# A change to a kernel

A Trainium2 kernel in raw Bass. Each change is traced through the code before it is run; then its result is given, and at the end why.

## The inputs

From the reference program:

~~~python
D_MODEL = 1024
BATCH = 1
SEQ = 512
DEPTH = 2
GRID_W = 64
CTX_LEN = 256
N_MIXERS = 4
HEAD_DIM = 64
ROPE_THETA = 10000.0
Q_BLOCK = 128
NORM_EPS = 1e-6
NEG_INF = -1e30
DA_HEADS = D_MODEL // (2 * HEAD_DIM)
DA_V_DIM = 2 * HEAD_DIM
SWA_HEADS = D_MODEL // HEAD_DIM
SWA_KV_HEADS = 4
SWA_WINDOW = 128
GA_HEADS = D_MODEL // HEAD_DIM
GA_KV_HEADS = 4
NA_HEADS = D_MODEL // HEAD_DIM
NA_ROWS = 8
NA_COLS = 16
N_GROUPS = 4
EXPERTS_PER_GROUP = 8
N_EXPERTS = N_GROUPS * EXPERTS_PER_GROUP
TOP_K = 2
D_EXPERT = D_MODEL // 2
MOE_BLOCK = 128
DEPTH_2 = 1
N_MIX_HEADS = D_MODEL // HEAD_DIM
HEADS_PER_MIXER = N_MIX_HEADS // 4
GROUP_WIDTH = HEADS_PER_MIXER * HEAD_DIM
MOBA_BLOCK = 256
MOBA_TOPK = 3
MLA_Q_RANK = D_MODEL // 4
MLA_KV_RANK = D_MODEL // 8
MLA_NOPE = HEAD_DIM
MLA_ROPE = HEAD_DIM // 2
MLA_V = HEAD_DIM
DILATED_BRANCHES = ((128, 1), (512, 4), (2048, 16))
SWA_KV_HEADS_2 = 2
SWA_KV_WIDTH = SWA_KV_HEADS_2 * HEAD_DIM
D_FF = 4 * D_MODEL
EPS = 1e-6
NEG = -1e30
def setup_inputs(seed=0):
    out = dict(first_inputs(seed))
    for name, value in second_inputs(seed + 1).items():
        if name != "x":
            out[name + "_2"] = value
    return out
def setup_inputs(seed=0):
    import zlib
    import numpy as np
    out = dict(_drawn_inputs(seed))
    spreads = {}
    factors = {'norm1_g': 5.55,
     'norm2_g': 3.397,
     'a_subln_g': 3.884,
     'b_sink': 8.0,
     'moe_router_g_b': 4.532,
     'moe_router_e_b': 7.262,
     'attn_norm_g_2': 2.968,
     'moba_q_g_2': 8.0,
     'moba_k_g_2': 8.0,
     'mla_qlat_g_2': 8.0,
     'mla_kvlat_g_2': 6.88,
     'mla_q_g_2': 8.0,
     'mla_k_g_2': 8.0,
     'dil_q_g_2': 8.0,
     'dil_k_g_2': 8.0,
     'swa_q_g_2': 8.0,
     'swa_k_g_2': 8.0,
     'group_out_g_2': 3.757,
     'mlp_norm_g_2': 3.669,
     'swa_sinks_2': 64.0}
    for name, (base, spread) in spreads.items():
        noise = np.random.default_rng([zlib.crc32(name.encode()), seed]).standard_normal(out[name].shape)
        drawn = base * np.exp(spread * noise) if base else spread * noise
        out[name] = jnp.asarray(drawn.astype(out[name].dtype))
    for name, factor in factors.items():
        out[name] = (out[name] * factor).astype(out[name].dtype)
    return out
~~~

## The kernel

This version passes the check below. Parts that the changes do not touch are left out, as marked.

~~~python
import math
from contextlib import ExitStack
import numpy as np
import concourse.bass as bass
from concourse import mybir
F32 = mybir.dt.float32
I32 = mybir.dt.int32
ALU = mybir.AluOpType
ACT = mybir.ActivationFunctionType
AX = mybir.AxisListType
P = 128
D = 1024
KD = D // P
SEQ, CTX = 512, 256
TX, TC = SEQ // P, CTX // P
NT = TX + TC
# ... lines 17 to 19 left out
NCHUNK = 512
EPS = 1e-6
NEG = -1e30
LAYERS = 2
NE, NG, EPG = 32, 4, 8
FE = 512
TB = 64
# ... lines 27 to 37 left out
def constants():
# ... lines 39 to 65 left out
    out["before"] = np.triu(np.ones((P, P), f), 1)
    out["ones"] = np.ones((P, P), f)
    place = np.arange(TB)
    octet, group = (place & 3) + (place >> 5 << 2), place >> 2 & 7
# ... lines 70 to 127 left out
def rope_heads(dve, nc, link, out, src, tmp, cos, sin, half):
    heads, width = src.shape[1], src.shape[2]
    pairs = width // (2 * half)
    link(nc.vector.tensor_tensor(out, src, middle(cos, heads), ALU.mult))
    for side in range(2):
        for a in range(pairs):
            lo, other = (2 * a + side) * half, (2 * a + 1 - side) * half
            op = nc.vector.tensor_tensor(tmp[:, :, lo:lo + half], src[:, :, other:other + half],
                                         middle(sin[:, lo:lo + half], heads), ALU.mult)
            if (side, a) != (1, pairs - 1):
                op.then_inc(link.sem, 1)
                link.n += 1
            else:
# ... lines 141 to 146 stand in the diff
    kind = lambda c, t: "value" if c >= 4 else "rope" if t >= TC else "plain"
    turned = [i for i, (c, t) in enumerate(items) if c < 4]
    groups, width = MOD_GROUPS, 4 * NCHUNK
    slices = [(g, k) for g in range(groups) for k in range(KD)]
    later = len(slices) - KD
    due = [max(0, later * (i - 3) // (len(items) - 4)) for i in range(len(items))]
# ... lines 153 to 158 stand in the diff
    with Phase(nc, "qkv0") as ph:
        vec = ph.sb("vec", [P, 2, KD])
        expn, whole, rest = (ph.sb(x, [P, 2, KD]) for x in ("expn", "whole", "rest"))
        act_v = ph.sb("act", [P, KD, 32])
        mod_w = ph.sb("mod_w", [P, ring, width])
# ... lines 164 to 174 left out
        x_hat, sq = v[:, 0:2, :], v[:, 2:4, :]
        quarter = lambda u: slice(u * P, (u + 1) * P)
        hat_bank = lambda j: acc[j % 4][:] if j < 8 else tp[j % 2][:].rearrange("p q n -> p (q n)")
        acc = [ph.ps(f"acc{i}", [P, NCHUNK]) for i in range(4)]
        tp = [ph.ps(f"tp{i}", [P, 4, P]) for i in range(2)]
# ... lines 180 to 186 stand in the diff
        x_in = [ph.sem(f"x_in{t}") for t in range(NT // 2)]
        w_in = [ph.sem(f"w_in{i}") for i in range(2 * w_ring)]
        bias_in = [ph.sem(f"bias_in{i}") for i in range(2)]
        block = ph.block()
        room = [x[:].rearrange("p c n -> p (c n)") for x in (q_t, k_t)]
        part_slice = lambda z: (mod_w[:, z % ring, :] if z >= 6 else
                                room[z // 3][:, z % 3 * width:(z % 3 + 1) * width]).rearrange(
                                    "p (k n) -> p k n", k=KD)
        @block.sync
        def _(sp):
            w_view = e["a_w_qkv"][0].rearrange("(k p) n -> p k n", p=P)
# ... lines 198 to 214 stand in the diff
                for j in range(4):
                    n0 = g % 3 * width + j * NCHUNK
                    if g == 0:
                        rows = e["mod_b"][0, j // 2 * D:(j // 2 + 1) * D].rearrange(
                            "(u a n) -> a u n", u=4, a=2)[j % 2]
# ... lines 220 to 222 left out
                    sp.dma_start(bias[32 * j:32 * j + 2, g % 2, :],
                                 e["mod_b"][g // 3, n0:n0 + NCHUNK].partition_broadcast(2)).then_inc(
                                     bias_in[g % 2], 16)
            def load_chunk(c):
                if c >= w_ring:
                    sp.wait_ge(s["mm_done"], NT * (c - w_ring + 1))
                for half in range(2):
                    load_half(c, half)
            def load_half(c, half):
                ks = slice(4 * half, 4 * half + 4)
                sp.dma_start(w[:, c % w_ring, ks, :],
                             w_view[:, ks, c * NCHUNK:(c + 1) * NCHUNK]).then_inc(
# ... lines 235 to 244 stand in the diff
                s["vec_in"], 16)
            def load_rows(pair):
                t = 2 * pair
                src = e["x"][0][(t - TC) * P:(t - TC + 2) * P, :] if t >= TC else e["ctx"][0]
                sp.dma_start(e["res"][:, t:t + 2, :], src.rearrange("(t p) d -> p t d", p=P)).then_inc(
# ... lines 250 to 255 left out
            load_slice(0)
            load_slice(1)
            sp.wait_ge(s["bias_clear"], 1)
            load_bias(0)
            load_half(0, 0)
            load_slice(2)
            load_slice(3)
            load_rows(2)
            load_slice(4)
            load_slice(5)
            load_half(0, 1)
            load_slice(6)
            load_slice(7)
            sp.dma_start(rope[:], e["c_axial"].rearrange("s (t p) d -> p s t d", p=P)).then_inc(
                s["rope_in"], 16)
            load_bias(1)
# ... lines 272 to 278 stand in the diff
            todo += [(i + 1, 3, load_bias, g + 2) for i, g in group_end.items() if g + 2 < groups]
            todo += [(0, 3, load_bias, 2)]
            for _, _, issue, n in sorted(todo, key=lambda x: x[:2]):
                issue(n)
            sp.wait_ge(s["ones_in"], 16 * 7)
        @block.gpsimd
        def _(pool):
            nc.gpsimd.memset(bias[:], 0.0).then_inc(s["bias_clear"], 1)
        @block.tensor
# ... lines 288 to 304 stand in the diff
                    j = 2 * t + half
                    if j >= 10:
                        pe.wait_ge(s["hat_read"], j - 1)
                    elif 4 <= j < 8:
                        pe.wait_ge(s["hat_read"], j - 3)
# ... lines 310 to 314 left out
            def turn(j):
                i = turned[j]
                pe.wait_ge(s["acc_read"], i + 1)
                if j >= 2:
                    pe.wait_ge(s["tp_read"], j - 1)
# ... lines 320 to 324 left out
                tr.then_inc(s["tp_done"], 1)
            pe.wait_ge(s["g_in"], 32)
            nc.tensor.transpose(tp[0][:, 0, 0:KD], gain_rows[:], e["ident"][0:KD, 0:KD]).then_inc(
                s["gain_turned"], 1)
            def use_quarter(u):
# ... lines 330 to 336 stand in the diff
                                              part_slice(2 * u + j // 2)[:, k, quarter(j % 2)],
                                              start=(k == 0), stop=(k == KD - 1))
                        if k == KD - 1 and j % 2 == 1:
                            mm.then_inc(s["slice_used"], 1)
                pe.wait_ge(s["slice_used"], 2 * u + 2)
                pe.sem_inc(s["quarter_done"], 1)
            def turn_rows(u):
                pe.wait_ge(s["quarter_added"], u + 1)
                nc.tensor.transpose(mod_acc[u % 2][:, P:2 * P], row[:, 0, quarter(u)], e["ident"][:]).then_inc(
                    s["mod_turned"], 1)
            def first_products(u, some):
                for i in some:
                    c, t = items[i]
                    for k in (2 * u, 2 * u + 1):
                        if i == 0 and k % 4 == 0:
                            pe.wait_ge(w_in[k // 4], 16)
                        if i == 0:
                            pe.wait_ge(s["ctx_ready"], k + 1)
                        if i == TC:
                            pe.wait_ge(s["x_ready"], k + 1)
                        mm = nc.tensor.matmul(acc[i][:], h_t[:, k, t * P:(t + 1) * P], w[:, 0, k, :],
                                              start=(k == 0), stop=(k == KD - 1))
                    if u == 3:
                        mm.then_inc(s["mm_done"], 1)
# ... lines 361 to 376 left out
            pe.wait_ge(s["gain_read"], 1)
# ... lines 378 to 387 left out
            for i, (c, t) in enumerate(items):
                if i < ahead:
                    continue
                pe.wait_ge(s["acc_read"], i - 3)
                for k in range(KD):
                    if t == 0 and k % 4 == 0:
                        pe.wait_ge(w_in[2 * (c % w_ring) + k // 4], 16 * (c // w_ring + 1))
                    if i == ahead:
                        pe.wait_ge(s["rest_ready"], k + 1)
                    mm = nc.tensor.matmul(acc[i % 4][:], h_t[:, k, t * P:(t + 1) * P],
                                          w[:, c % w_ring, k, :], start=(k == 0), stop=(k == KD - 1))
                mm.then_inc(s["mm_done"], 1)
                for z in after[i]:
# ... lines 401 to 408 left out
        def _(dve):
            link = Chain(dve, s["step"])
            v_ = nc.vector
            def finish_rows(g):
                dve.wait_ge(s["group_done"], g)
                dve.wait_ge(bias_in[g % 2], 16 * 4 * (g // 2 + 1))
                if g >= 3:
# ... lines 416 to 421 stand in the diff
            link(v_.tensor_scalar(rest[:], vec[:], -1.0, None, ALU.mult))
            link(v_.tensor_scalar(rest[:], rest[:], 80.0, -80.0, ALU.min, ALU.max))
            link(v_.tensor_scalar(whole[:], rest[:], LOG2E, ROUND, ALU.mult, ALU.add))
            link(v_.tensor_scalar(expn[:], whole[:], ROUND, None, ALU.subtract))
            link(v_.scalar_tensor_tensor(rest[:], expn[:], -LN2_HI, rest[:], ALU.mult, ALU.add))
            v_.scalar_tensor_tensor(rest[:], expn[:], -LN2_LO, rest[:], ALU.mult, ALU.add).then_inc(
                s["rest_done"], 1)
            link(v_.tensor_single_scalar(whole[:].bitcast(I32), whole[:].bitcast(I32), 23,
                                         ALU.logical_shift_left))
            dve.wait_ge(s["exp_done"], 1)
            link(v_.tensor_tensor(expn[:], expn[:], expn[:], ALU.mult))
            link(v_.tensor_tensor(expn[:], expn[:], expn[:], ALU.mult))
            link(v_.tensor_tensor(expn[:], expn[:], whole[:], ALU.mult))
            link(v_.tensor_scalar(expn[:], expn[:], 1.0, None, ALU.add))
            link(v_.reciprocal(expn[:], expn[:]))
            v_.tensor_tensor(act_v[:, :, 0:2].rearrange("p k v -> p v k"), vec[:], expn[:],
                             ALU.mult).then_inc(s["act_done"], 1)
            def hat(t):
                if t >= 2:
                    dve.wait_ge(s["hat_turned"], 2 * (t - 1))
                v_.tensor_scalar(x_hat[:, t % 2, :], e["res"][:, t, :], rstd[:, t:t + 1], None,
                                 ALU.mult).then_inc(s["hat_done"], 1)
            def inverse_roots(part):
                cols = stats[part]
                dve.wait_ge(s["sq_done"], cols.stop)
                dve.wait_ge(s["std_done"], part + 1)
                rsqrt_mean(v_, link, rstd[:, cols], std[:, cols], ss[:, cols], tmp[:, cols], 1.0 / D)
            def add_quarter(u):
# ... lines 450 to 452 left out
                v_.tensor_tensor(row[:, 0, quarter(u)], mod_acc[u % 2][:, 0:P], bias[:, 0, quarter(u)],
                                 ALU.add).then_inc(s["quarter_added"], 1)
            def vectors(u):
                dve.wait_ge(s["mod_turned"], u + 1)
                v_.tensor_copy(shift_scale[:, :, u, :],
                               mod_acc[u % 2][:, P:2 * P].rearrange("p (j x) -> p x j", x=32)[:, 0:2, :]).then_inc(
                                   s["mod_read"], 1)
                dve.wait_ge(s["mod_read"], u + 1)
                ks = slice(2 * u, 2 * u + 2)
                v_.scalar_tensor_tensor(mul[:, :, ks], shift_scale[:, :, u, 2:4], 1.0,
                                        middle(gain[:, ks], 2), ALU.add, ALU.mult).then_inc(
                                            s["mods_done"], 1)
                dve.wait_ge(s["mods_done"], u + 1)
                if u == 0:
                    dve.wait_ge(s["hat_read"], 2 * TC)
                for k in (2 * u, 2 * u + 1):
                    x = h_t[:, k, 0:CTX]
                    v_.tensor_scalar(x, x, mul[:, 1, k:k + 1], shift(1, k), ALU.mult,
                                     ALU.add).then_inc(s["ctx_ready"], 1)
# ... lines 472 to 474 left out
            dve.wait_ge(s["gain_turned"], 1)
            v_.tensor_copy(gain[:], tp[0][:, 0, 0:KD]).then_inc(s["gain_read"], 1)
            add_quarter(0)
            dve.wait_ge(s["gain_read"], 1)
# ... lines 479 to 489 left out
            dve.sem_inc(s["rows_done"], 1)
            dve.wait_ge(s["rope_in"], 16)
            j = 0
            for i, (c, t) in enumerate(items):
                dve.wait_ge(s["mm_done"], i + 1)
                if kind(c, t) == "value":
                    v_.tensor_copy(v[:, t, (c - 4) * NCHUNK:(c - 3) * NCHUNK],
                                   acc[i % 4][:]).then_inc(s["acc_read"], 1)
                else:
                    if j >= stages:
                        dve.wait_ge(s["tp_done"], j - stages + 1)
# ... lines 501 to 503 left out
                    if kind(c, t) == "plain":
                        v_.tensor_copy(dst, src).then_inc(s["acc_read"], 1)
                    else:
                        rope_heads(dve, nc, link, dst, src, rope_tmp[:], rope[:, 0, t - TC, :],
# ... lines 508 to 513 stand in the diff
        def _(act):
            act.wait_ge(s["rest_done"], 1)
            nc.scalar.activation(expn[:], rest[:], ACT.Exp, scale=0.25).then_inc(s["exp_done"], 1)
            act.wait_ge(s["eps_done"], 1)
            def square(t):
# ... lines 519 to 523 left out
            def root(part):
                cols = stats[part]
# ... lines 526 to 535 left out
            def modulate(k, t, done):
                act.wait_ge(s["mods_done"], k // 2 + 1)
# ... lines 538 to 546 left out
            modulate(0, TC, s["x_ready"])
            modulate(1, TC, s["x_ready"])
            square(4)
            square(5)
            modulate(2, TC, s["x_ready"])
            modulate(3, TC, s["x_ready"])
            root(1)
            modulate(4, TC, s["x_ready"])
            modulate(5, TC, s["x_ready"])
            copy_hat(4)
            modulate(6, TC, s["x_ready"])
            modulate(7, TC, s["x_ready"])
            copy_hat(5)
            act.wait_ge(s["hat_read"], 2 * NT)
            for k in range(KD):
                modulate(k, TC + 2, s["rest_ready"])
            for j, i in enumerate(turned):
                c, t = items[i]
                act.wait_ge(s["tp_done"], j + 1)
                dst = (q_t, k_t)[c // 2][:, 4 * (c % 2):4 * (c % 2) + 4, t * P:(t + 1) * P]
                nc.scalar.activation(dst, tp[j % 2][:], ACT.Copy,
                                     scale=0.125 if c < 2 else 1.0).then_inc(s["tp_read"], 1)
def diff_attention(nc, e, q_t, k_t, v, o, lam_v, lam_in, rows_stored):
# ... lines 570 to 575 left out
    with Phase(nc, "dif") as ph:
# ... lines 577 to 603 left out
        def _(pe):
            def scores(g):
# ... lines 606 to 609 left out
                for n0 in range(0, width, NCHUNK):
                    w = min(NCHUNK, width - n0)
                    for m, rows in enumerate(HALVES):
                        mm = nc.tensor.matmul(unit(g, m)[:, n0:n0 + w],
                                              q_t[rows, h, t * P:(t + 1) * P],
                                              k_t[rows, h, n0:n0 + w], start=True, stop=True)
                        if n0 + w == width:
# ... lines 617 to 627 left out
            def turn_b(g):
# ... lines 629 to 631 left out
                else:
                    pe.sem_inc(s["turned_b"], 1)
# ... lines 634 to 693 left out
        def _(act):
# ... lines 695 to 712 left out
            def read_b(g):
# ... lines 714 to 717 left out
                else:
                    act.sem_inc(s["read_b"], 1)
# ... lines 720 to 738 left out
def out_steps(n_tiles):
    todo = [(i, c, k) for i in range(n_tiles - 1) for c in range(2) for k in range(KD)]
    at = [[] for _ in range(KD * n_tiles + 1)]
    for g in range(len(at)):
        while todo and len(at[g]) < 2 and g >= KD * todo[0][0] + (6 if todo[0][2] < 4 else 10):
            at[g].append(todo.pop(0))
    assert not todo
    return at
def window_attention(nc, e, q_t, k_t, v, o_t, sinks, masks, tables_in, p):
# ... lines 748 to 766 left out
    first = [0]
    for parts in batches:
        first.append(first[-1] + len(parts))
    with Phase(nc, "swa") as ph:
# ... lines 771 to 804 left out
        def _(pe):
# ... lines 806 to 818 left out
            def turn(g, j):
# ... lines 820 to 822 left out
                z = first[g] + j
# ... lines 824 to 830 left out
            def weigh(g):
# ... lines 832 to 834 left out
                pe.wait_ge(s["read_t"], first[g + 1])
# ... lines 836 to 868 left out
        def _(dve):
            link = Chain(dve, s["step"])
            v_ = nc.vector
            dve.wait_ge(tables_in, 32)
            link(v_.tensor_scalar(sinks[:], sinks[:], -1.0, None, ALU.mult))
            def mask_and_max(g):
                b, c = order[g]
                width = kt(g) * P
                for m in range(2):
# ... lines 878 to 884 left out
                    if m == 0:
                        v_.tensor_copy(masked[:, g % 2, :, width], sinks[:, 2 * c:2 * c + 2]).then_inc(
                            s["sunk"], 1)
            def scale(g):
                width = kt(g) * P
                dve.wait_ge(s["exped"], 2 * g + 2)
                link(v_.reciprocal(inv[:], total[:, g % 3, :]))
                for m in range(2):
                    x = prob[:, g % 3, m, 0:width]
                    v_.tensor_scalar(x, x, inv[:, m:m + 1], None, ALU.mult).then_inc(s["scaled"], 1)
                dve.wait_ge(s["scaled"], 2 * g + 2)
            def read_out(x):
                b, c = order[4 * x]
                dve.wait_ge(s["weighed"], 4 * x + 4)
                v_.tensor_copy(o_t[:, c:c + 4, b * P:(b + 1) * P], out[:]).then_inc(
                    s["out_read"], 1)
            def add_products(i, c):
# ... lines 902 to 909 left out
                v_.tensor_tensor(p["part"], acc[:], p["gate"][:, cols], ALU.mult).then_inc(s["taken"], 1)
                dve.wait_ge(s["taken"], j + 1)
                v_.tensor_tensor(dst, dst, p["part"], ALU.add).then_inc(s["added"], 1)
# ... lines 913 to 923 left out
            link(v_.scalar_tensor_tensor(p["mul"][:], p["mul"][:], 1.0, p["n_g"][:], ALU.add, ALU.mult))
            v_.memset(p["eps"][:], EPS).then_inc(s["rooted"], 1)
        @block.scalar
        def _(act):
# ... lines 928 to 933 left out
            def exponential(g):
                width = kt(g) * P
                if g >= 3:
                    act.wait_ge(s["turned"], first[g - 2])
# ... lines 938 to 944 left out
            def read_t(g, j):
                lo, hi = batches[g][j]
                z = first[g] + j
# ... lines 948 to 976 left out
def finish_out_1(nc, e, o_t, q_t, k_t, logits, ring, p):
    last = TX - 1
    with Phase(nc, "out1") as ph:
# ... lines 980 to 987 left out
        names = "mm_done added n_sq_done n_std_done h_done n_tp_done n_tp_read lg_done lg_read stored step"
# ... lines 989 to 991 left out
        def _(sp):
            load_expert(sp, e, ring, 0, 0)
            for i in range(TX):
                t = TC + i
                sp.wait_ge(s["h_done"], i + 1)
                sp.dma_start(e["h_dram"][t * P:(t + 1) * P, :], h[:, i, :]).then_inc(s["stored"], 16)
            sp.wait_ge(s["stored"], 16 * TX)
        @block.tensor
        def _(pe):
            def products(c):
# ... lines 1002 to 1004 left out
                mm.then_inc(s["mm_done"], 1)
# ... lines 1006 to 1032 left out
        def _(dve):
# ... lines 1034 to 1042 left out
            def add_products(c):
                cols = slice(c * NCHUNK, (c + 1) * NCHUNK)
                dst = e["res"][:, TC + last, cols]
                dve.wait_ge(s["mm_done"], c + 1)
                link(v.tensor_tensor(p["part"], acc[c][:], p["gate"][:, cols], ALU.mult))
                v.tensor_tensor(dst, dst, p["part"], ALU.add).then_inc(s["added"], 1)
# ... lines 1049 to 1062 left out
            dve.sem_inc(s["n_sq_done"], 1)
# ... lines 1064 to 1094 left out
def project_out(nc, e, name, o, tiles, heads, gain, gain_scale, w_dram, gate, norm_gain, shift_scale,
# ... lines 1096 to 1098 left out
    with Phase(nc, name) as ph:
# ... lines 1100 to 1108 left out
        part = ph.sb("part", [P, NCHUNK])
        n_g = ph.sb("n_g", [P, D])
        mul, add = (ph.sb(x, [P, len(vecs), D]) if vecs else None for x in ("mul", "add"))
# ... lines 1112 to 1123 left out
        names = ("vec_in g_in sq_done summed std_done eps_done o_done tp_done tp_read mm_done added n_vec_in "
# ... lines 1125 to 1127 left out
        stored = [ph.sem(f"stored{i}") for i in range(2)]
# ... lines 1129 to 1132 left out
        def _(sp):
# ... lines 1134 to 1159 left out
            if store is not None:
                for i, t in enumerate(tiles):
                    sp.wait_ge(s["h_done"], i + 1)
                    sp.dma_start(store[t * P:(t + 1) * P, :], h[:, i % 2, :]).then_inc(
                        stored[i % 2], 16)
                for b in range(2):
                    sp.wait_ge(stored[b], 16 * (nt // 2))
# ... lines 1167 to 1177 left out
        def _(act):
            def square_slices(i):
                if gain is None or i >= nt:
                    return
                if i >= 1:
                    act.wait_ge(s["summed"], i)
                nc.scalar.activation(sq[:], o[:, i, :], ACT.Square).then_inc(s["sq_done"], 1)
            def root_slices(i):
                if gain is None or i >= nt:
                    return
                act.wait_ge(s["summed"], i + 1)
                nc.scalar.activation(std[:, i, :], ss[:, i, :], ACT.Sqrt, scale=heads / D,
                                     bias=eps[:]).then_inc(s["std_done"], 1)
            def copy_o(i):
                for half in range(2):
                    act.wait_ge(s["tp_done"], 2 * i + half + 1)
                    if i >= 2:
                        act.wait_ge(s["mm_done"], 2 * i - 2)
                    nc.scalar.copy(o_t[:, i % 2, 4 * half:4 * half + 4, :],
                                   tp[half][:]).then_inc(s["tp_read"], 1)
# ... lines 1198 to 1233 left out
        def _(dve):
# ... lines 1235 to 1237 left out
            def scale_slices(i):
# ... lines 1239 to 1242 left out
                v.tensor_reduce(ss[:, i, :], sq[:].rearrange("p (h d) -> p h d", h=heads), AX.X,
                                ALU.add).then_inc(s["summed"], 1)
                dve.wait_ge(s["summed"], i + 1)
                rsqrt_mean(v, link, rstd[:, i, :], std[:, i, :], ss[:, i, :], tmp[:, i, :], heads / D,
                           lambda: dve.wait_ge(s["std_done"], i + 1), gain_scale)
                slices = o[:, i, :].rearrange("p (h d) -> p h d", h=heads)
                link(v.tensor_tensor(slices, slices, inner(rstd[:, i, :], width), ALU.mult))
                if i == 0:
                    dve.wait_ge(s["g_in"], 16)
                if gain.shape[0] == width:
                    op = v.tensor_tensor(slices, slices, middle(g[:, 0:width], heads), ALU.mult)
# ... lines 1254 to 1256 left out
            def add_products(i):
                for c in range(2):
# ... lines 1259 to 1263 left out
                    dve.wait_ge(s["mm_done"], j + 1)
# ... lines 1265 to 1267 left out
                    link(v.tensor_tensor(part[:], acc[j % 3][:], gates[:, side(tiles[i]), cols],
                                         ALU.mult))
                    v.tensor_tensor(dst, dst, part[:], ALU.add).then_inc(s["added"], 1)
                    dve.wait_ge(s["added"], j + 1)
            def normalise_tile(i):
# ... lines 1273 to 1277 left out
                if i >= 2:
                    dve.wait_ge(s["n_tp_done"], 2 * (i - 1))
                    if store is not None:
                        dve.wait_ge(stored[i % 2], 16 * (i // 2))
# ... lines 1282 to 1315 left out
        def _(pe):
            def turn_o(i):
                pe.wait_ge(s["o_done"], i + 1)
                for half in range(2):
                    if i >= 1:
                        pe.wait_ge(s["tp_read"], 2 * i - 1 + half)
# ... lines 1322 to 1325 left out
                    tr.then_inc(s["tp_done"], 1)
            def products(i, c):
                if gain is not None:
                    pe.wait_ge(s["tp_read"], 2 * i + 2)
# ... lines 1330 to 1339 left out
                mm.then_inc(s["mm_done"], 1)
# ... lines 1341 to 1381 left out
def route(nc, e, layer, tiles, logits, r, ring):
    nt = len(tiles)
    with Phase(nc, f"route{layer}") as ph:
        before, lanes, rowid, half, rev = (e[x] for x in ("before", "lanes", "rowid", "half", "rev"))
# ... lines 1386 to 1404 left out
        def _(pe):
# ... lines 1406 to 1410 left out
            nc.tensor.matmul(where[:], e["ones"][:], sums[:], start=False, stop=True).then_inc(
# ... lines 1412 to 1428 left out
        def _(dve):
            v = nc.vector
            link = Chain(dve, s["step"])
            row = lambda j: small[:, j, :]
            def first_max(hot_out, best, place, values, scratch, order):
# ... lines 1434 to 1466 left out
            v.tensor_tensor(r["tg"][:], lg, inner(row(0), NG), ALU.subtract).then_inc(s["gexp_in"], 1)
            v.tensor_tensor(r["gap"][:], row(3), row(2), ALU.subtract).then_inc(s["wexp_in"], 1)
# ... lines 1469 to 1475 left out
    return dict(first=ExitStack(), second=ExitStack(), scope=ExitStack(), layer=layer, wg={}, wu={},
                wd={}, g_in=sems("g_in"), u_in=sems("u_in"), d_in=sems("d_in"),
                next_in=[one(f"next_in{c}") for c in range(5)], vec_in=[one(f"vec_in{x}") for x in range(2)],
                last_out=one("last_out"))
def add_part(nc, ring, scope, name, b):
    shape = [P, FE // P, D] if name == "wd" else [P, 2, 4, FE]
    ring[name][b] = ring[scope].enter_context(
        nc.sbuf_tensor(f"moe{ring['layer']}_{name}{b}", shape, F32, side="right"))
# ... lines 1484 to 1491 left out
        ring[name] = ring["second"].enter_context(
            nc.sbuf_tensor(f"moe{ring['layer']}_last_{name}", shape, dt, side="right"))
# ... lines 1494 to 1507 left out
        mm = nc.tensor.matmul(out[half], ring["hit"][HALVES[half], :], ring["y"][HALVES[half], :],
                              start=True, stop=True)
# ... lines 1510 to 1521 left out
    src = rows[x] if isinstance(x, int) else rows[bass.ds(x, 1)].rearrange("o p n -> (o p) n")
# ... lines 1523 to 1525 left out
    src = rows[x] if isinstance(x, int) else rows[bass.ds(x, 1)].rearrange("o p n -> (o p) n")
# ... lines 1527 to 1529 left out
    src = rows[x] if isinstance(x, int) else rows[bass.ds(x, 1)].rearrange("o p n -> (o p) n")
    sp.dma_start(ring["wd"][b][:].rearrange("p a n -> p (a n)"), src).then_inc(ring["d_in"][b], 16)
def load_chunk(sp, ring, w, widths, c):
    n0 = sum(widths[:c])
    part = w.rearrange("(k p) n -> p k n", p=P)[:, :, n0:n0 + widths[c]]
    sp.dma_start(next_chunks(ring, widths)[c], part).then_inc(ring["next_in"][c], 16)
def enter_1_loads(e, ring, sp):
    (mul, add), (gates, rest) = ([x[:, i] for i in range(2)] for x in next_vectors(ring))
# ... lines 1538 to 1551 left out
def experts(nc, e, layer, tiles, r, ring, head, next_loads):
# ... lines 1553 to 1555 left out
    last = NE - 1
# ... lines 1557 to 1561 left out
    with Phase(nc, f"moe{layer}") as ph:
# ... lines 1563 to 1577 left out
        first, more = (ph.sb(x, [P, 2, nt]) for x in ("first", "more"))
# ... lines 1579 to 1596 left out
        part = [gate[0][:], up[0][:]]
# ... lines 1598 to 1607 left out
        def count_of(eng):
            eng.wait_ge(s["x_ready"], 1)
# ... lines 1610 to 1636 left out
        def _(pool):
            last_token = pool.to_reg(2 * NT * P - 1)
            last_result = pool.to_reg(4 * NT * P - 1)
            def gather(b, i, count):
# ... lines 1641 to 1644 left out
                pool.sem_inc(s["indexed"], 1)
# ... lines 1646 to 1649 left out
            def gather_last():
# ... lines 1651 to 1654 left out
                pool.sem_inc(s["indexed"], 1)
# ... lines 1656 to 1659 left out
            def scatter(b, column, i, count):
# ... lines 1661 to 1664 left out
                pool.sem_inc(s["indexed"], 1)
# ... lines 1666 to 1671 left out
            for i in range(last):
                b = i % 2
                pool.wait_ge(s["turned_x"], i + 1)
                if i == last - 2:
                    pool.wait_ge(s["x_ready"], 1)
# ... lines 1677 to 1680 left out
                if i >= 1:
                    pool.wait_ge(y_out[1 - b], 16 * ((i + 1) // 2))
                    pool.sem_inc(s["y_free"], 1)
                if i == 8:
                    n = count_of(pool)
            def two_extra(i2):
                for j in range(2):
# ... lines 1688 to 1692 left out
                    pool.sem_inc(s["y_free"], 1)
# ... lines 1694 to 1697 left out
            pool.sem_inc(s["landed"], 1)
            pool.wait_ge(y_out[1], 16 * (NE // 2 - 1 + (n + 1) // 2))
            pool.sem_inc(s["landed"], 1)
# ... lines 1701 to 1703 left out
            pool.sem_inc(s["landed"], 1)
        @block.tensor
        def _(pe):
# ... lines 1707 to 1794 left out
            last_part(nc, ring, part).then_inc(s["part_done"], 1)
# ... lines 1796 to 1831 left out
        def _(dve):
# ... lines 1833 to 1900 left out
            def list_extra(ends):
# ... lines 1902 to 1912 left out
                dve.sem_inc(s["x_ready"], 1)
# ... lines 1914 to 1964 left out
            dve.wait_ge(s["part_done"], 1)
# ... lines 1966 to 1982 left out
def layer_0(nc, e, stack):
# ... lines 1984 to 1988 left out
    with sb("a_buffer", [P, NT * D], F32) as buffer:
        h_t = buffer[:].rearrange("p (k n) -> p k n", k=KD)
        o = buffer[:].rearrange("p (t d) -> p t d", t=NT)
        with sb("a_q", [P, 8, NT * P], F32) as q_t, sb("a_k", [P, 8, NT * P], F32) as k_t, \
# ... lines 1993 to 1995 left out
            stored = [nc.alloc_semaphore(f"rows_stored{i}") for i in range(2)]
# ... lines 1997 to 2000 left out
            def rows_stored(sp):
                sp.wait_ge(stored[0], 16 * 4 * (MOD_GROUPS // 2 - 1))
                sp.wait_ge(stored[1], 16 * 4 * (MOD_GROUPS // 2))
            enter_layer_0(nc, e, h_t, q_t, k_t, v, row, stored, lam_load)
            diff_attention(nc, e, q_t, k_t, v, o, lam_v, lam_in, rows_stored)
        ring = weight_ring(nc, 0, tiles)
# ... lines 2007 to 2016 left out
def enter_layer_1(nc, e, r, ring, h_t, q_t, k_t, v_t, next_loads):
    tiles = [*range(TC, NT), *range(TC)]
    items = [(i, c) for i, t in enumerate(tiles) for c in ([0, 1, 2] if t >= TC else [2])]
    first = [next(j for j, it in enumerate(items) if it[0] == i) for i in range(NT)] + [len(items)]
    side = lambda t: 0 if t >= TC else 1
    with Phase(nc, "qkv1") as ph:
        w = next_chunks(ring, [NCHUNK] * 3)
        (mul, add), (gates, rest) = ([x[:, i] for i in range(2)] for x in next_vectors(ring))
# ... lines 2025 to 2058 left out
        def _(act):
# ... lines 2060 to 2073 left out
            def copy_heads(j):
                i, c = items[j]
                t = tiles[i]
                act.wait_ge(s["tp_done"], j + 1)
# ... lines 2078 to 2080 left out
                else:
                    cols = slice((t - TC) * P, (t - TC + 1) * P)
                    nc.scalar.activation(q_t[:, 4 * c:4 * c + 4, cols], tp[j % 2][:], ACT.Copy,
                                         scale=-0.125).then_inc(s["tp_read"], 1)
# ... lines 2085 to 2097 left out
        def _(dve):
# ... lines 2099 to 2123 left out
            def rotate(j):
                i, c = items[j]
                t = tiles[i]
                dve.wait_ge(s["mm_done"], j + 1)
                if j >= 3:
                    dve.wait_ge(s["tp_done"], j - 2)
# ... lines 2130 to 2144 left out
                v.tensor_copy(v_t[:, t, :], acc[j % 3][:, 4 * HD:8 * HD]).then_inc(s["acc_read"], 1)
# ... lines 2146 to 2163 left out
        def _(pe):
# ... lines 2165 to 2174 left out
            def turn_heads_of(j):
                pe.wait_ge(s["acc_read"], j + 1)
                if j >= 2:
                    pe.wait_ge(s["tp_read"], j - 1)
# ... lines 2179 to 2183 left out
                tr.then_inc(s["tp_done"], 1)
            busy_array(nc, e, acc[0], 24)
            turn_h(0)
            for j, (i, c) in enumerate(items):
# ... lines 2188 to 2192 left out
                if j >= 3:
                    pe.wait_ge(s["acc_read"], j - 2)
# ... lines 2195 to 2197 left out
                mm.then_inc(s["mm_done"], 1)
# ... lines 2199 to 2251 left out
def enter_block_2(nc, e, r, ring, buffer, hh, mq, mk, mv, m_gains, m_line):
# ... lines 2253 to 2256 left out
    with Phase(nc, "in2") as ph:
# ... lines 2258 to 2287 left out
        place = {x: n for n, x in enumerate(x for x in order if x[0] in ("latents", "heads"))}
# ... lines 2289 to 2323 left out
        def _(act):
# ... lines 2325 to 2328 left out
            def root(kind, i, dst, src, width):
                if kind in ("latents", "heads"):
                    act.wait_ge(s["summed"], place[kind, i] + 1)
# ... lines 2332 to 2342 left out
            def heads(i):
                act.wait_ge(s["hh_read"], n_chunks * (i + 1))
                if i:
                    act.wait_ge(s["summed"], place["latents", i])
# ... lines 2347 to 2354 left out
            def copy_h(i):
                for half in range(2):
                    act.wait_ge(s["tp_done"], 2 * i + half + 1)
                    if i >= 1:
                        act.wait_ge(s["mm_done"], n_chunks * i)
                    nc.scalar.copy(h_tile[:, 4 * half:4 * half + 4, :], tp[half][:]).then_inc(
                        s["tp_read"], 1)
            def copy_hh(i, c):
                n0, width = chunks[c]
                j = i * n_chunks + c
                act.wait_ge(s["mm_done"], j + 1)
                nc.scalar.copy(hh[:, i, n0:n0 + width], acc[j % 3][:, 0:width]).then_inc(s["hh_read"], 1)
# ... lines 2367 to 2406 left out
        def _(dve):
# ... lines 2408 to 2424 left out
            def norms(i):
# ... lines 2426 to 2430 left out
                if i >= 1:
                    dve.wait_ge(s["tp_done"], 2 * i)
                v.scalar_tensor_tensor(h, res, n_rstd[:, 1, one], g, ALU.mult,
                                       ALU.mult).then_inc(s["h_done"], 1)
            def heads(i):
                dve.wait_ge(s["sq_done"], place["latents", i] + 1)
# ... lines 2437 to 2439 left out
                dve.wait_ge(s["summed"], place["latents", i] + 1)
# ... lines 2441 to 2449 left out
                dve.wait_ge(s["sq_done"], place["heads", i] + 1)
# ... lines 2451 to 2458 left out
                sums.then_inc(s["summed"], 1)
                dve.wait_ge(s["summed"], place["heads", i] + 1)
# ... lines 2461 to 2511 left out
        def _(pe):
            def turn_h(i):
                pe.wait_ge(s["h_done"], i + 1)
                for half in range(2):
                    if i >= 1:
                        pe.wait_ge(s["tp_read"], 2 * i - 1 + half)
# ... lines 2518 to 2521 left out
                    tr.then_inc(s["tp_done"], 1)
            def products(i, c):
                n0, width = chunks[c]
# ... lines 2525 to 2527 left out
                if c == 0:
                    pe.wait_ge(s["tp_read"], 2 * i + 2)
# ... lines 2530 to 2535 left out
                mm.then_inc(s["mm_done"], 1)
# ... lines 2537 to 2587 left out
def turn_heads(nc, e, hh, mq, mk, q_t, k_t, gains, line, next_loads):
    with Phase(nc, "turn2") as ph:
# ... lines 2590 to 2621 left out
        def _(act):
# ... lines 2623 to 2625 left out
            act.wait_ge(s["summed"], 2)
            nc.scalar.activation(std[:], ss[:], ACT.Sqrt, scale=1.0 / QK, bias=eps[:]).then_inc(
                s["std_done"], 1)
            for j, (_, rows, which, slot, scale) in enumerate(jobs):
                if j >= early and j % 2:
                    continue
                act.wait_ge(s["tp_done"], j + 1)
# ... lines 2633 to 2636 left out
        def _(dve):
# ... lines 2638 to 2643 left out
            for j in range(2):
                dve.wait_ge(s["sq_done"], j + 1)
                v.tensor_reduce(ss[:, j], sq[:, j], AX.X, ALU.add).then_inc(s["summed"], 1)
# ... lines 2647 to 2652 left out
            for j, (_, rows, which, slot, scale) in enumerate(jobs):
                if j < early or j % 2 == 0:
                    continue
                dve.wait_ge(s["tp_done"], j + 1)
# ... lines 2657 to 2660 left out
        def _(pe):
            pe.wait_ge(s["dk_done"], 2)
            for j, (src, rows, _, _, _) in enumerate(jobs):
# ... lines 2664 to 2673 left out
                tr.then_inc(s["tp_done"], 1)
def causal_attention(nc, e, q_t, k_t, hh, mv, o, sinks, masks, sinks_in, masks_in):
# ... lines 2676 to 2693 left out
    first = [0]
    for parts in batches:
        first.append(first[-1] + len(parts))
    with Phase(nc, "att2") as ph:
# ... lines 2698 to 2709 left out
        def _(pe):
# ... lines 2711 to 2732 left out
            def weigh(g):
# ... lines 2734 to 2736 left out
                pe.wait_ge(s["read_t"], first[g + 1])
# ... lines 2738 to 2794 left out
        def _(act):
            def exponential(g):
                width = kt(g) * P
                if g >= 3:
                    act.wait_ge(s["turned"], first[g - 2])
# ... lines 2800 to 2826 left out
SIDE = FF // 2
# ... lines 2828 to 2835 left out
def load_step(sp, e, w, loaded, n):
    part = w[mlp_slot(n)]
    for side in range(2):
        if n < UP_STEPS:
            n0 = side * SIDE + n * 2 * P
# ... lines 2841 to 2854 left out
    return sum(step_loads(x) for x in range(n + 1) if mlp_slot(x) == mlp_slot(n))
def mlp(nc, e, h, w, buffer, loaded):
    pairs = 2 * UP_STEPS
    last = MLP_GROUPS - 1
    half = SEQ // 2
    with Phase(nc, "mlp") as ph:
# ... lines 2861 to 2882 left out
        def _(sp):
# ... lines 2884 to 2887 left out
            for q in range(2):
                for x, (t, c) in enumerate([(q, 0), (q + 2, 1), (q, 1), (q + 2, 0)]):
                    cols = slice(c * NCHUNK, (c + 1) * NCHUNK)
                    sp.wait_ge(s["added"], 4 * q + x + 1)
                    sp.dma_start(rows[:, t, cols], e["res"][:, TC + t, cols]).then_inc(s["stored"], 16)
            sp.wait_ge(s["stored"], 16 * 8)
# ... lines 2894 to 3010 left out
        def _(dve):
# ... lines 3012 to 3085 left out
            def add_results(q):
# ... lines 3087 to 3097 left out
                dve.sem_inc(s["folded"], 1)
# ... lines 3099 to 3102 left out
                dve.sem_inc(s["folded"], 1)
                dve.sem_inc(s["added"], 1)
                link(add(res(1, 1), res(1, 1), mix_s[:]))
                dve.sem_inc(s["added"], 1)
# ... lines 3107 to 3109 left out
                dve.sem_inc(s["folded"], 1)
                dve.sem_inc(s["added"], 1)
                dve.wait_ge(s["finished"], 7 * q + 7)
                link(add(res(1, 0), res(1, 0), bank(q, 6)[:]))
                dve.sem_inc(s["added"], 1)
# ... lines 3115 to 3184 left out
def kernel(**inputs):
# ... lines 3186 to 3189 left out
    def give(name, a):
        arrays[name] = np.ascontiguousarray(a)
        return nc.dram_tensor(name, a.shape, F32, kind="ExternalInput").ap()
# ... lines 3193 to 3199 left out
    e["mod_dram"] = nc.dram_tensor("mod_scratch", (2, LAYERS * 6 * D), F32, kind="Internal").ap()
# ... lines 3201 to 3205 left out
~~~

## The check

Each version is built for the chip and then run in the instruction-level simulator with its race detector on. The run must end, and the outputs must be finite and agree with the reference within bounds. A version can fail by a data race, a semaphore race, a deadlock, NaN or inf, wrong values, a read of memory that it has not written, or a refusal by the build. The simulator fills memory that was never written with NaN and refuses most reads of bytes that still belong to an earlier tile. The race detector takes semaphore waits and drains, with what follows from them, as order. Queue order serves between TensorE's matmuls and transposes, except in the row-tile case below; on another engine it does not order a compute instruction's write after an earlier compute instruction's read, whatever the distance. It also counts as data races, when nothing orders them, two engines on one PSUM bank and 32-partition quadrant, reads included; two matmuls from different row tiles of one tiling mode into one bank and quadrant; and two Pool instructions in which different Q7 cores both read or both write the same 16 partitions, the cores being counted from each operand's start partition. A wait on an engine's compute instruction covers its earlier compute instructions. Most reads of SBUF or PSUM bytes last written under another tensor's name are refused, padding included.

## Change 1, to the kernel above

~~~diff
--- before.py
+++ after.py
@@ -141,6 +141,19 @@
                 link(op)
     return nc.vector.tensor_tensor(out, out, tmp, ALU.add)
 MOD_GROUPS = 6
+SUMMED_GROUPS = (4, 5)
+def mod_slot(z):
+    first = KD * SUMMED_GROUPS[0]
+    if z < first:
+        return z % 3
+    g, k = divmod(z - first, KD)
+    if k == 0:
+        return (2, 1)[g]
+    return ((1, 0), (0, 2))[g][k % 2]
+def mod_loads(z):
+    return sum(mod_slot(x) == mod_slot(z) for x in range(6, z + 1))
+def mod_before(z):
+    return max(x for x in range(z) if mod_slot(x) == mod_slot(z))
 def enter_layer_0(nc, e, h_t, q_t, k_t, v, row, stored, next_loads):
     tiles = list(range(NT))
     items = [(c, t) for c in range(6) for t in tiles]
@@ -153,6 +166,7 @@
     after = [range(KD + (due[i - 1] if i else 0), KD + due[i]) for i in range(len(items))]
     place = {z: i for i, zs in enumerate(after) for z in zs}
     group_end = {place[KD * g + KD - 1]: g for g in range(1, groups)}
+    summed = range(KD * SUMMED_GROUPS[0], len(slices))
     ring, w_ring, stages = 3, 2, 3
     ahead = 4
     stats = [slice(0, 4), slice(4, NT)]
@@ -180,7 +194,7 @@
         mod_acc = [ph.ps(f"mod_acc{i}", [P, NCHUNK]) for i in range(2)]
         names = ("vec_in g_in ones_in rope_in exp_done act_done step rest_done sq_done std_done "
                  "eps_done hat_done hat_turned hat_read slice_used quarter_done quarter_added group_done "
-                 "rows_done gain_turned mod_turned mod_read mods_done ctx_ready x_ready mm_done acc_read tp_done tp_read bias_clear gain_read rest_ready")
+                 "slice_added part_done rows_done gain_turned mod_turned mod_read mods_done ctx_ready x_ready mm_done acc_read tp_done tp_read bias_clear gain_read rest_ready")
         s = {x: ph.sem(x) for x in names.split()}
         mod_in = [ph.sem(f"mod_in{i}") for i in range(ring)]
         early_in = [ph.sem(f"early_in{i}") for i in range(6)]
@@ -198,17 +212,23 @@
             def load_slice(z):
                 g, k = slices[z]
                 if z >= 6 + ring:
-                    sp.wait_ge(s["slice_used"], z - ring + 1)
+                    last = mod_before(z)
+                    if last not in summed:
+                        sp.wait_ge(s["slice_used"], last + 1)
+                    elif last % KD == 0:
+                        sp.wait_ge(s["part_done"], last // KD - SUMMED_GROUPS[0] + 1)
+                    else:
+                        sp.wait_ge(s["slice_added"], last - summed[0] + 1)
                 src = e["mod_w"][g // 3].rearrange("(p k) n -> p k n", k=KD)
                 if g == 0:
                     u, side = k // 2, k % 2
                     n0 = side * D + u * 2 * P
                     sp.dma_start(part_slice(z), src[:, :, n0:n0 + 2 * P]).then_inc(
-                        mod_in[z % ring] if z >= 6 else early_in[z], 16)
+                        mod_in[mod_slot(z)] if z >= 6 else early_in[z], 16)
                     return
                 n0 = g % 3 * width
-                sp.dma_start(mod_w[:, z % ring, :], src[:, k, n0:n0 + width]).then_inc(
-                    mod_in[z % ring], 16)
+                sp.dma_start(mod_w[:, mod_slot(z), :], src[:, k, n0:n0 + width]).then_inc(
+                    mod_in[mod_slot(z)], 16)
             def load_bias(g):
                 if g >= 2:
                     sp.wait_ge(s["rows_done"], g - 1)
@@ -235,10 +255,11 @@
                                  w_in[2 * (c % w_ring) + half], 16)
             def store_rows(g):
                 sp.wait_ge(s["rows_done"], g + 1)
+                of = 1 if g in SUMMED_GROUPS else 2
                 for j in range(4):
                     n0 = g * width + j * NCHUNK
-                    sp.dma_start(e["mod_dram"][:, n0:n0 + NCHUNK],
-                                 row[32 * j:32 * j + 2, g % 2, :]).then_inc(stored[g % 2], 16)
+                    sp.dma_start(e["mod_dram"][0:of, n0:n0 + NCHUNK],
+                                 row[32 * j:32 * j + of, g % 2, :]).then_inc(stored[g % 2], 16)
             sp.dma_start(vec[:, 0, :], e["c"][0].rearrange("(p k) -> p k", k=KD)).then_inc(
                 s["vec_in"], 16)
             sp.dma_start(vec[:, 1, :], e["c_ctx"].rearrange("(p k) -> p k", k=KD)).then_inc(
@@ -272,7 +293,7 @@
             for name in ("ones", "before", "iota", "lanes", "rowid", "half", "rev"):
                 sp.dma_start(e[name], e[f"c_{name}"]).then_inc(s["ones_in"], 16)
             next_loads(sp)
-            todo = [(place[z - ring] if z - ring >= KD else -1, 0, load_slice, z)
+            todo = [(place[mod_before(z)] if mod_before(z) >= KD else -1, 0, load_slice, z)
                     for z in range(KD, len(slices))]
             todo += [(NT * (c - 1) - 1 if c >= w_ring else -1, 1, load_chunk, c) for c in range(1, 6)]
             todo += [(i + 1, 2, store_rows, g) for i, g in group_end.items()]
@@ -288,17 +309,33 @@
         def _(pe):
             def use_slice(z):
                 g, k = slices[z]
-                pe.wait_ge(mod_in[z % ring], 16 * (z // ring - 1))
+                if z in summed:
+                    if k == KD - 1:
+                        sum_part(g, z)
+                    return
+                pe.wait_ge(mod_in[mod_slot(z)], 16 * mod_loads(z))
                 if k == 0:
                     pe.wait_ge(s["rows_done"], max(1, g - 1))
                 for j in range(4):
                     mm = nc.tensor.matmul(mod_acc[g % 2][32 * j:32 * j + 32, :], act_v[:, k, :],
-                                          mod_w[:, z % ring, j * NCHUNK:(j + 1) * NCHUNK],
+                                          mod_w[:, mod_slot(z), j * NCHUNK:(j + 1) * NCHUNK],
                                           start=(k == 0), stop=(k == KD - 1))
                 mm.then_inc(s["slice_used"], 1)
                 if k == KD - 1:
                     pe.wait_ge(s["slice_used"], z + 1)
                     pe.sem_inc(s["group_done"], 1)
+            def sum_part(g, z):
+                if g == SUMMED_GROUPS[0]:
+                    pe.wait_ge(s["ones_in"], 16 * 7)
+                pe.wait_ge(s["rows_done"], g - 1)
+                pe.wait_ge(s["slice_added"], z - summed[0] + 1)
+                for j in range(4):
+                    mm = nc.tensor.matmul(mod_acc[g % 2][32 * j:32 * j + 32, :], e["ones"][:, 0:32],
+                                          mod_w[:, mod_slot(KD * g), j * NCHUNK:(j + 1) * NCHUNK],
+                                          start=True, stop=True)
+                mm.then_inc(s["part_done"], 1)
+                pe.wait_ge(s["part_done"], g - SUMMED_GROUPS[0] + 1)
+                pe.sem_inc(s["group_done"], 1)
             def turn_hat(t):
                 pe.wait_ge(s["hat_done"], t + 1)
                 for half in range(2):
@@ -330,7 +367,7 @@
                 if u >= 2:
                     pe.wait_ge(s["mod_read"], u - 1)
                 for z in (2 * u, 2 * u + 1):
-                    pe.wait_ge(mod_in[z % ring] if z >= 6 else early_in[z], 16)
+                    pe.wait_ge(mod_in[mod_slot(z)] if z >= 6 else early_in[z], 16)
                 for k in range(KD):
                     for j in range(4):
                         mm = nc.tensor.matmul(mod_acc[u % 2][32 * j:32 * j + 32, 0:P], act_v[:, k, :],
@@ -416,6 +453,18 @@
                     dve.wait_ge(stored[g % 2], 16 * 4 * ((g - 1) // 2 if g % 2 else g // 2 - 1))
                 v_.tensor_tensor(row[:, g % 2, :], mod_acc[g % 2][:], bias[:, g % 2, :],
                                  ALU.add).then_inc(s["rows_done"], 1)
+            def add_slice(z):
+                g, k = slices[z]
+                part = mod_w[:, mod_slot(KD * g), :]
+                dve.wait_ge(mod_in[mod_slot(z)], 16 * mod_loads(z))
+                if z > summed[0]:
+                    dve.wait_ge(s["slice_added"], z - summed[0])
+                if k == 0:
+                    v_.tensor_scalar(part, part, act_v[:, k, 0:1], None, ALU.mult).then_inc(
+                        s["slice_added"], 1)
+                else:
+                    v_.scalar_tensor_tensor(part, mod_w[:, mod_slot(z), :], act_v[:, k, 0:1], part, ALU.mult,
+                                            ALU.add).then_inc(s["slice_added"], 1)
             v_.memset(eps[:], EPS).then_inc(s["eps_done"], 1)
             link(v_.memset(act_v[:], 0.0))
             dve.wait_ge(s["vec_in"], 32)
@@ -508,6 +557,9 @@
                                    rope[:, 1, t - TC, :], 16).then_inc(s["acc_read"], 1)
                 if i - 1 in group_end:
                     finish_rows(group_end[i - 1])
+                for z in after[i]:
+                    if z in summed:
+                        add_slice(z)
             if len(items) - 1 in group_end:
                 finish_rows(group_end[len(items) - 1])
         @block.scalar
~~~

### Trace

1. The hunks in order.
   - `mod_slot`, `mod_loads`, `mod_before`, `SUMMED_GROUPS`: a new map of slices z to the three slots of `mod_w`.
   - `summed = range(32, 48)`.
   - Semaphores `slice_added` and `part_done` are added.
   - `load_slice`: its wait, destination slot and semaphore now follow the map.
   - `store_rows`: one row instead of two for groups 4 and 5.
   - `todo`: the sort key becomes `place[mod_before(z)]`.
   - `use_slice` skips summed slices; `sum_part` runs four matmuls on `e["ones"][:, 0:32]` into `mod_acc[g % 2]`.
   - `use_quarter`: index only.
   - `add_slice` on VectorE multiplies and accumulates in `mod_w`, and the VectorE item loop calls it.

2. The slot map. For z below 32 the slot is `z % 3`, so z = 29, 30, 31 sit in slots 2, 0, 1. Group 4 gives z = 32 slot 2, then 33..39 alternate 0,1,0,1,0,1,0. Group 5 gives z = 40 slot 1, then 41..47 alternate 2,0,2,0,2,0,2. The partial sums live in slot 2 (z = 32) and slot 1 (z = 40).
   `mod_before`: 32→29, 33→30, 34→31, 35→33, 36→34, 37→35, 38→36, 39→37, 40→38, 41→32, 42→39, 43→41, 47→45.

3. Does `mod_loads` agree with the old count `z // ring - 1`? For z = 6 both give 1; for z = 9 both give 2; for z = 31, slot 1 holds 7, 10, ..., 31, which is 9, and 31 // 3 - 1 = 9. The counts agree for z below 32. A slot is reloaded only after its earlier slice is consumed, so one load per semaphore is in flight.

4. The load waits. For z = 34, `last` = 31 is not summed and `slice_used >= 32` is asked, which use of z = 31 supplies. For z = 35, `last` = 33 asks `slice_added >= 2`. For z = 41, `last` = 32, `32 % KD == 0`, so `sp.wait_ge(s["part_done"], 1)`. For z = 42, `last` = 39 asks `slice_added >= 8`. Each names the true last reader of its slot, so overwriting is closed as far as memory goes.

5. Does VectorE's arithmetic order itself? `add_slice(z)` waits `slice_added >= z - 32` before the next read of `part`, so the read-after-write that the Trainium skill's Vector engine page says needs a semaphore has one. `scalar_tensor_tensor` reads two SBUF tensors and a [P, 1] fp32 scalar, all starting at partition 0. Operands are legal.

6. `sum_part`: ones in column block 0:32 times the partial sum puts the partition total on all 32 rows of each quadrant, start and stop both set. The output is 512 fp32, one bank. It waits `rows_done >= g - 1`, the same guard as before on the bank's previous reader. `ones_in >= 112` is a total over all seven loads. The stored row count drops to one; four DMAs of 16 still feed `stored`, so the later totals hold. Whether row 1 of the scratch for these columns is read later depends on left-out lines and is not decided here.

7. Can SP's queue order satisfy these waits? The loads are issued in `sorted(todo, key=lambda x: x[:2])`, and SP blocks on each `wait_ge` in turn. The key of load z is `place[mod_before(z)]`. For z = 41 that is `place[32]`, the item after which slice 32 enters the sum, whereas the wait is on `part_done`, which comes only after slice 39. The question is whether load 41 stands ahead of loads that slice 39 needs.

8. Numbers. `items` has 6 × 6 = 36 entries, `slices` 48, `later` = 40, and `due[i] = max(0, 40 * (i - 3) // 32)`. due[20] = 21, due[21] = 22, due[22] = 23, due[23] = 25, due[24] = 26, due[25] = 27, due[26] = 28, due[27] = 30, due[28] = 31, due[29] = 32. With `after[i] = range(8 + due[i-1], 8 + due[i])`: after[21] = {29}, after[22] = {30}, after[23] = {31, 32}, after[24] = {33}, after[25] = {34}, after[26] = {35}, after[27] = {36, 37}, after[28] = {38}, after[29] = {39}.

9. Keys of the loads: 32 → place[29] = 21; 33 → place[30] = 22; 34 → place[31] = 23; 35 → place[33] = 24; 36 → place[34] = 25; 37 → place[35] = 26; 38 → place[36] = 27; 39 → place[37] = 27; 40 → place[38] = 28; 41 → place[32] = 23. The sorted order is 32, 33, 34, 41, 35, 36, and so on: 34 and 41 share (23, 0), the stable sort keeps 34 first, and 41 precedes 35.

10. Following it on the machine. SP issues loads 32, 33, 34, then stops at `part_done >= 1`. That increment is made only in `sum_part(4, 39)` on TensorE, which first waits `slice_added >= 39 - 32 + 1 = 8`. VectorE reaches `slice_added` = 3 after z = 34, then `add_slice(35)` waits `mod_in[0]` for load 35, which is behind load 41 on SP. No other engine issues these loads or increments `part_done`. The cycle is SP load 41 → TensorE `sum_part` → VectorE `add_slice(35)` → SP load 35. It depends on no timing.

11. Does anything release it? The `z >= 6 + ring` test is true for 41, so the wait is not skipped. The early loads, chunk loads and `store_rows` entries change nothing in the relative order of 41 and 35. The cycle stays closed.

12. The mirror case in group 5: slot 1 has no load after z = 40, so `part_done` 2 is never a load's wait. Only load 41 is affected.

13. Weighing. The slot map, counts, arithmetic and bank guards above hold; the doubt over scratch row 1 sits in left-out lines and would come later. The sorted position of load 41 stalls SP on every schedule, before layer 0's modulation rows are complete. The forecast is a hang.

Verdict before the run: it deadlocks (chance of passing: 3 in 100).

### Result

The version deadlocked.

~~~text
DeadlockException: Deadlock detected!
simulate(): machine quiescent with 21 timeline(s) still parked — deadlock:
  Core 0: PE waits for DVE, DVE waits for SP, SP waits for PE.
  The program has branches, so an instruction said to be still to come may never run.
  Core 0: PE is stuck at I-1025 (Matmult, kernel.py:333): qkv0_slice_added (Sem121) is 3 and must be >= 8. DVE I-1415 (TensorScalarPtr, kernel.py:466) would add 1, but comes 1 instruction after I-1414, where DVE is stuck; 12 more instructions would add to it.
  Core 0: DVE is stuck at I-1414 (EventSemaphore, just before kernel.py:466): qkv0_mod_in0 (Sem137) is 160 and must be >= 176. SP I-182 (DMACopy, kernel.py:230) would add 16, but comes 3 instructions after I-177, where SP is stuck; 5 more instructions would add to it.
  Core 0: SP is stuck at I-177 (DMACopy, kernel.py:230): qkv0_part_done (Sem122) is 0 and must be >= 1. PE I-1028 (Matmult, kernel.py:333) would add 1, but comes 3 instructions after I-1025, where PE is stuck; 1 more instruction would add to it.
  Core 0: PL is stuck at I-1623 (EventSemaphore, just before kernel.py:99): barrier_Pool_Activation
~~~

## Trying a fix

Steps 9 and 10 found it: SP I-177 is load 41, stuck at `part_done` 0 of 1; PE has `slice_added` 3 of 8; DVE has `mod_in0` 160 of 176, lacking load 35. Load 41's sort key must be the place of slice 39, where `part_done` is raised.

~~~diff
--- before.py
+++ after.py
@@ -155,4 +155,9 @@
 def mod_before(z):
     return max(x for x in range(z) if mod_slot(x) == mod_slot(z))
+def mod_freed(z):
+    last = mod_before(z)
+    if last >= KD * SUMMED_GROUPS[0] and last % KD == 0:
+        return last + KD - 1
+    return last
 def enter_layer_0(nc, e, h_t, q_t, k_t, v, row, stored, next_loads):
     tiles = list(range(NT))
@@ -294,5 +299,5 @@
                 sp.dma_start(e[name], e[f"c_{name}"]).then_inc(s["ones_in"], 16)
             next_loads(sp)
-            todo = [(place[mod_before(z)] if mod_before(z) >= KD else -1, 0, load_slice, z)
+            todo = [(place[mod_freed(z)] if mod_freed(z) >= KD else -1, 0, load_slice, z)
                     for z in range(KD, len(slices))]
             todo += [(NT * (c - 1) - 1 if c >= w_ring else -1, 1, load_chunk, c) for c in range(1, 6)]
~~~

Load 41 now has key `place[39]` = 29, behind loads 35 to 40 and just ahead of 42, whose key is also 29. Slices 41 and 42 are first needed after item 31, and `store_rows(4)` has key 30, so no new cycle appears. Waits and slots stay as they were. The remaining risk is row 1 of `mod_dram` for groups 4 and 5: a left-out line may read it, now unwritten, which would be a second fault. Chance of passing: 77 in 100.

The patched version passed the check.

The run confirms that keying load 41 by slice 39 ends the deadlock and that no second fault shows in the check; the patched version was not run on a chip. The patch cures the fault. The try says that the key must be the place of slice 39, which is stricter than the cycle requires: it opens once load 41 stands behind load 39, and the key 27 would already do that. The patch adds no wait and gives up no overlap, since load 41 could not pass `part_done` any earlier, and it leaves the rest of the change as it was. The forecast's doubt over row 1 of `mod_dram` rested on left-out lines, and the run shows no failure from it.

## Why change 1 failed

The rule, from the code and the message: SP issues its loads in sorted order and blocks on each `wait_ge`, so a load must not be queued ahead of loads that its own wait needs. Before the change, the key `place[z - ring]` and the wait `slice_used` named the same slice.

A chip would hang too: the ring lies in semaphore waits that no timing changes, and the Trainium skill's page on debugging hangs lists unsatisfiable waits as a cause (not run).

The trace in hindsight. The forecast was right, and steps 9 and 10 decided it. Step 13 is false on one point: `e["mod_w"][g // 3]` makes groups 0 to 2 layer 0's, and their last slice, 23, falls at item 16, so layer 0's rows are complete before SP stalls. What is missing is layer 1's: the rows of groups 4 and 5 are not formed, and `store_rows(3)`, with key 24, stands behind load 41. This does not touch the ring. Step 6 left open whether row 1 of the scratch for groups 4 and 5 is read later, resting on left-out lines. The patched version keeps the one-row store and passes, so that doubt brings no failure in the simulator. It also keeps the slot map, the counts and the VectorE sums of steps 2 to 5.

To carry over. When a buffer slot's last reader changes from one use to the end of a sum, check that the key which sorts the loads on an in-order issuing queue still puts each load behind every load that its semaphore wait depends on. A key that names the same event as the wait is a simple way to get this.
